# A change to a kernel

A Trainium2 kernel in Tile. Each change is traced through the code before it is run; then its result is given, and at the end why.

## The inputs

From the reference program:

~~~python
D_MODEL = 2048
BATCH = 1
SEQ = 256
DEPTH = 2
N_A_LAYERS = DEPTH // 2
N_B_LAYERS = DEPTH - N_A_LAYERS
MEM_LEN = 256
MEM_HEADS = 4
MEM_HEAD_DIM = 128
MEM_WIDTH = MEM_HEADS * MEM_HEAD_DIM
MIX_WIDTH = D_MODEL
POOL_WIDTH = MIX_WIDTH - MEM_WIDTH
POOL_WINDOWS = (2, 4, 8, 16)
N_POOL_GROUPS = len(POOL_WINDOWS)
POOL_GROUP = POOL_WIDTH // N_POOL_GROUPS
DIFF_HEAD_DIM = 64
DIFF_V_DIM = 2 * DIFF_HEAD_DIM
DIFF_HEADS = POOL_WIDTH // DIFF_V_DIM
DIFF_QK_WIDTH = DIFF_HEADS * DIFF_HEAD_DIM
DIFF_V_WIDTH = DIFF_HEADS * DIFF_V_DIM
KV_WIDTH = 2 * DIFF_QK_WIDTH + DIFF_V_WIDTH
ROPE_THETA = 500000.0
ROPE_DIM = DIFF_HEAD_DIM // 4
D_FF = 4 * D_MODEL
Q_BLOCK = 128
EPS = 1e-6
NEG_INF = -1e30
kernel_name = 'yoco_pool_diffattn_memory_hybrid'
_drawn_inputs = setup_inputs
def setup_inputs(seed: int = 0) -> dict:
    key = jax.random.key(seed)
    ks = jax.random.split(key, 20)
    f32 = jnp.float32
    def nrm(k, shape, scale):
        return jax.random.normal(k, shape, f32) * scale
    def gain(k, shape, noise=0.02):
        return 1.0 + noise * jax.random.normal(k, shape, f32)
    return {
        'x': nrm(ks[0], (BATCH, SEQ, D_MODEL), 1.0),
        'mem': nrm(ks[1], (BATCH, MEM_LEN, D_MODEL), 1.0),
        'mix_norm': gain(ks[2], (DEPTH, D_MODEL)),
        'w_in': nrm(ks[3], (DEPTH, D_MODEL, MIX_WIDTH), D_MODEL ** -0.5),
        'w_out': nrm(ks[4], (DEPTH, MIX_WIDTH, D_MODEL), 0.5 * MIX_WIDTH ** -0.5),
        'mem_norm': gain(ks[5], (DEPTH, D_MODEL)),
        'w_mem_kv': nrm(ks[6], (DEPTH, D_MODEL, 2 * MEM_WIDTH), D_MODEL ** -0.5),
        'mem_q_norm': gain(ks[7], (DEPTH, MEM_HEAD_DIM)),
        'mem_k_norm': gain(ks[8], (DEPTH, MEM_HEAD_DIM)),
        'ffn_norm': gain(ks[9], (DEPTH, D_MODEL)),
        'w_ff1': nrm(ks[10], (DEPTH, D_MODEL, D_FF), D_MODEL ** -0.5),
        'w_ff2': nrm(ks[11], (DEPTH, D_FF, D_MODEL), 0.5 * D_FF ** -0.5),
        'pool_w': nrm(ks[12], (N_A_LAYERS, N_POOL_GROUPS, POOL_GROUP, POOL_GROUP), POOL_GROUP ** -0.5),
        'pool_scale': gain(ks[13], (N_A_LAYERS, POOL_WIDTH), 0.1),
        'kv_norm': gain(ks[14], (D_MODEL,)),
        'w_kv': nrm(ks[15], (D_MODEL, KV_WIDTH), D_MODEL ** -0.5),
        'k_norm': gain(ks[16], (DIFF_HEAD_DIM,)),
        'q_norm': gain(ks[17], (N_B_LAYERS, DIFF_HEAD_DIM)),
        'diff_lambda': nrm(ks[18], (N_B_LAYERS, 4, DIFF_HEAD_DIM), 0.1),
        'subln_norm': gain(ks[19], (N_B_LAYERS, DIFF_V_DIM)),
    }
def setup_inputs(seed=0):
    import zlib
    import numpy as np
    out = dict(_drawn_inputs(seed))
    spreads = {}
    factors = {'mix_norm': 6.318,
     'mem_norm': 8.0,
     'mem_q_norm': 8.0,
     'mem_k_norm': 8.0,
     'ffn_norm': 3.539,
     'kv_norm': 8.0,
     'k_norm': 8.0,
     'q_norm': 8.0,
     'subln_norm': 8.0}
    for name, (base, spread) in spreads.items():
        noise = np.random.default_rng([zlib.crc32(name.encode()), seed]).standard_normal(out[name].shape)
        drawn = base * np.exp(spread * noise) if base else spread * noise
        out[name] = __import__('jax').numpy.asarray(drawn.astype(out[name].dtype))
    for name, factor in factors.items():
        out[name] = (out[name] * factor).astype(out[name].dtype)
    return out
~~~

## The kernel

This version passes the check below. Parts that the changes do not touch are left out, as marked.

~~~python
import math
from contextlib import ExitStack
import numpy as np
import concourse.bass as bass
import concourse.tile as tile
from concourse import mybir
from concourse._compat import with_exitstack
F32 = mybir.dt.float32
F32R = mybir.dt.float32r
BF16 = mybir.dt.bfloat16
AF = mybir.ActivationFunctionType
ALU = mybir.AluOpType
AX = mybir.AxisListType
PSUM = bass.MemoryType.PSUM
P = 128
T = 256
NK = 16
HEADS = 12
EPS = 1e-6
LAM_INIT = 0.8 - 0.6 * math.exp(-0.3)
NH = 725
NBLK = 5800
SLOTS, AHEAD, LOADS, KOFF, RAWS = 6, 3, 3, 2, 4
LAG = 4
CN = 0.5 ** (1.0 / 3.0)
LNC = math.log(CN)
G_MIX, G_MEM, G_FFN, G_KV = 0, 32, 64, 96
G_PS, G_MQ, G_MK, G_QN, G_KN, G_SUB = 112, 124, 126, 128, 129, 130
G_QR, G_KR = 131, 163
NPAR = 195
C_ID, C_MASK, C_COS, C_SIN, C_INV = 0, 128, 256, 288, 320
NCST = 336
NLAM = 256
WIN = (2, 4, 8, 16)
class Nothing:
    def _same(self, *a, **k):
        return self
    __call__ = __getattr__ = __getitem__ = __enter__ = _same
    __add__ = __radd__ = __sub__ = __rsub__ = __mul__ = __rmul__ = __floordiv__ = __neg__ = _same
    def __exit__(self, *a):
        return False
class Plan:
    def __init__(self):
        self.entries = []
        self.npos = 0
        self.jobs = []
        self.slabs = []
        self.whole = set()
    def close(self):
        prep = []
        for job in self.jobs:
            if job[0] == "N" and job[1] // 2 in self.whole:
                if job[1] % 2:
                    continue
                job = ("R", job[1] // 2)
            if job[0] == "S" and job[2] == 0:
                prep.insert(max(0, len(prep) - KOFF), ("K", job[1]))
            prep.append(job)
# ... lines 59 to 62 left out
        for p in prep:
            if p[0] == "K":
                self.loads += [("S", p[1], 0), ("S", p[1], 1)]
            elif p[0] == "N" and p[1] % 2 == 0:
                self.loads.append(("N", p[1] // 2))
            elif p[0] == "R":
                self.loads.append(("N", p[1]))
            self.need[p] = len(self.loads) - 1
        rows = sorted(self.loads, key=lambda r: r[0] == "N" and 8 * r[1] + 8 > self.npos)
        self.row = {r: h for h, r in enumerate(rows)}
        of = {}
        pos = 0
        for what in self.entries:
# ... lines 76 to 80 left out
class Feed:
    def __init__(self, tc, wst, wpool, rows, plan, dry):
        self.tc, self.nc, self.wst, self.wpool, self.rows = tc, tc.nc, wst, wpool, rows
# ... lines 84 to 87 left out
        self.raw = {}
# ... lines 89 to 92 left out
        if not dry:
            self.hi = wpool.tile([P, SLOTS * 512], F32R, name="hi_ring")
            self.lo = wpool.tile([P, SLOTS * 512], F32R, name="lo_ring")
            self.busy = [False] * (SLOTS + 2)
            self.at = 0
    def load(self, upto):
        while self.lp < min(upto, len(self.plan.loads)):
# ... lines 100 to 102 left out
            if r[0] == "N":
                n = min(1024, (self.plan.npos - 8 * r[1]) * P)
                t = self.wpool.tile([P, 1024], F32, tag="raw", bufs=RAWS, name=f"raw{h}")
            else:
                self.turn += 1
                c = self.turn % (3 + len(self.more))
                if c > 2:
                    pool, tag = self.more[c - 3]
                    self.lent[r] = tag
                    t = pool.tile([P, 1024], F32, tag=tag, name=f"slab{h}")
                else:
                    t = self.rows.tile([P, 1024], F32, tag="rows", bufs=3, name=f"slab{h}")
                other = self.plan.row[("S", r[1], 1)]
            step = 512 if self.lp == 0 else 1024
            for c in range(0, n, step):
                m = min(step, n - c)
                self.nc.sync.dma_start(t[:, c : c + m], self.wst[h, :, c : c + m])
            if r[0] == "S" and r[2] == 0:
                self.nc.gpsimd.dma_start(
                    t[:, 512:1024], self.wst[other, :, 512:1024], accum_op=ALU.add
# ... lines 123 to 136 left out
        self.at = a + n
        return a
    def _split(self, job, src, n):
# ... lines 140 to 147 left out
        cast = self.nc.scalar.copy(hi, src)
        if self.pp < 2 or job[0] == "S" and job[2] == 0:
            self.tc.keep_in_program_order(cast)
        self.nc.vector.tensor_sub(lo, src, hi.bitcast(F32))
# ... lines 152 to 157 left out
            if not self._split(p, self.raw[("N", p[1])], 2):
                return False
            del self.raw[("N", p[1])]
            return True
        if p[0] == "N":
            r = ("N", p[1] // 2)
            c = p[1] % 2 * 512
            if not self._split(p, self.raw[r][:, c : c + 512], 1):
                return False
            if c:
                del self.raw[r]
            return True
        ra, rb = self.raw[("S", p[1], 0)], self.raw[("S", p[1], 1)]
        t = ra[:, 0:512]
        if p[0] == "K":
            return True
        src, n = ((ra, 2), (t, 1), (rb, 2), (rb, 2))[p[2]]
        if not self._split(p, src, n):
            return False
        if p[2] == 0:
            sub(t, t, ra[:, 512:1024])
        if p[2] == 2:
            two = rb.rearrange("p (a c) -> p a c", a=2)
            add(two, t.unsqueeze(1).to_broadcast([P, 2, 512]), two)
        if p[2] == 3:
            for r in (("S", p[1], 0), ("S", p[1], 1)):
                del self.raw[r]
                self.lent.pop(r, None)
        return True
    def fill(self, job):
        i = self.plan.where[job]
        while self.pp < min(i + 1 + AHEAD, len(self.plan.prep)):
            if not self._prepare(self.plan.prep[self.pp]):
                assert self.pp > i
                break
            self.pp += 1
    def free(self, job):
        for i in self.split.pop(job)[2]:
            self.busy[i] = False
    def skip(self, what):
        if self.dry:
            self.plan.entries.append(what)
        self.pos += what[4]
    def quad(self, what):
        job = ("N", self.pos // 4)
        if self.dry:
            self.plan.entries.append(what)
            if self.pos % 4 == 0:
                self.plan.jobs.append(job)
                if self.rows_whole:
                    self.plan.whole.add(self.pos // 8)
            return Nothing(), Nothing()
        if self.pos // 8 in self.plan.whole:
            job = ("R", self.pos // 8)
            if self.pos % 8 == 0:
                self.fill(job)
            c = self.pos // 4 % 2 * 512
            return tuple(x[:, c : c + 512] for x in self.split[job][:2])
        if self.pos % 4 == 0:
            self.fill(job)
        return self.split[job][:2]
    def block(self, what):
        hi, lo = self.quad(what)
        s = slice(self.pos % 4 * P, self.pos % 4 * P + P)
        return hi[:, s], lo[:, s]
    def used(self, n=1):
        self.pos += n
        if self.dry:
            self.plan.npos = self.pos
        elif (self.pos - 1) // 8 in self.plan.whole:
            if self.pos % 8 == 0:
                self.free(("R", self.pos // 8 - 1))
        elif self.pos % 4 == 0:
            self.free(("N", self.pos // 4 - 1))
    def slab(self, rows):
        if self.dry:
            self.plan.slabs.append(rows)
        self.slab_no += 1
        return self.slab_no - 1
    def job(self, n, j):
        job = ("S", n, j)
        if self.dry:
            self.plan.jobs.append(job)
            return Nothing(), Nothing()
        self.fill(job)
        return self.split[job][:2]
    def job_used(self, n, j):
        if not self.dry:
            self.free(("S", n, j))
STEPS = (1, 2, 3, 4, 6, 7, 8, 10)
NB = 26
PHASES = (
    ("A", 0, 2), ("B", 0, 6), ("A", 2, 11), ("B", 6, 16), ("A", 11, 21), ("B", 16, 26), ("A", 21, 32)
)
LAST = len(PHASES) - 1
def ffn_plan(tiles):
    ready = {}
    for t, what in enumerate(tiles):
        if what[0] == "f" and what[1] % 2:
            ready[what[1] // 2] = t + LAG
    jobs = [(p, i, j) for p, (_, a, b) in enumerate(PHASES) for i in range(a, b) for j in range(4)]
    items = []
    turns = {}
    phase = since = 0
    for t, what in enumerate(tiles):
        room = 2 if phase == 0 or since < 2 else 4
        if room == 4 and since % 2 and what[0] == "f":
            room = 5
        since += 1
        first = len(items)
        while jobs and room and ready[jobs[0][1]] <= t and jobs[0][0] == phase:
            items.append(("s", *jobs.pop(0)))
            room -= 1
            if not jobs or jobs[0][0] != phase:
                items.append(("end", phase))
                if PHASES[phase][2] == NB:
                    turns = {60 + h: h for h in range(4)}
                phase += 1
                since = 0
                break
        if t in turns:
            assert len(items) - first > 2
            items.insert(first + 2, ("turn", turns[t]))
        items.append(what)
    assert not jobs
    return items
class Halves:
    def __init__(self, parts, n=NK // 2):
        self.parts = parts
        self.n = n
    def __getitem__(self, key):
        p, k, *rest = key
        n = self.n
        if isinstance(k, slice):
            h = k.start // n
            k = slice(k.start - n * h, k.stop - n * h)
        else:
            h, k = divmod(k, n)
        return self.parts[h][(p, k, *rest)]
@with_exitstack
def trunk(ctx: ExitStack, tc: tile.TileContext, *args):
    plan = Plan()
    none = Nothing()
    program(none, none, plan, True, *[none] * len(args))
    plan.close()
    program(ctx, tc, plan, False, *args)
    return plan.order
def program(ctx, tc, plan, dry, xT, memT, par, lam, cst, wst, yT):
    nc = tc.nc
    cp = ctx.enter_context(tc.tile_pool(name="cp", bufs=1))
    sp = ctx.enter_context(tc.tile_pool(name="sp", bufs=1))
    wp = ctx.enter_context(tc.tile_pool(name="wp", bufs=1))
    tp = ctx.enter_context(tc.tile_pool(name="tp", bufs=1))
    vp = ctx.enter_context(tc.tile_pool(name="vp", bufs=1))
    pp = ctx.enter_context(tc.tile_pool(name="pp", bufs=1, space=PSUM))
    dp = ctx.enter_context(tc.tile_pool(name="dp", bufs=1, space=bass.MemoryType.DRAM))
    nc.scalar.preload_act_table_set("natural_log_exp_and_others")
    feed = Feed(tc, wst, wp, tp, plan, dry)
    acc = {}
    pend = {}
    now = [0]
    def at(d, fn, rank=0):
        pend.setdefault(now[0] + d, []).append((rank, fn))
    def tick():
        now[0] += 1
        for _, fn in sorted(pend.pop(now[0], []), key=lambda r: r[0]):
            fn()
    def flush():
        while pend:
            tick()
    def vt(name):
        return vp.tile([P, T], F32, tag="v", bufs=6, name=name)
    def bk(tag, name, shape=(P, 512)):
        return pp.tile(list(shape), F32, tag=tag, bufs=1, name=name)
    turnm = [0]
    def mmt(name):
        turnm[0] += 1
        return bk(f"m{(turnm[0] - 1) % 3}", name)
    def stt(out, a, s, b, op0, op1, **kw):
        nc.vector.scalar_tensor_tensor(out=out, in0=a, scalar=s, in1=b, op0=op0, op1=op1, **kw)
    param = cp.tile([P, NPAR], F32, name="param")
    const = cp.tile([P, NCST - P], F32, name="const")
    def in_halves(name):
        return Halves(
            [sp.tile([P, NK // 2, 512], F32R, tag=f"S2{i}", name=f"{name}{i}") for i in "ab"]
        )
    memraw = sp.tile([P, NK, T], F32, tag="S1", name="memraw")
    def resid_part(i, name):
        return sp.tile([P, 4, T], F32, tag=f"resid{i}", name=name)
    resid = Halves([resid_part(i, f"resid{i}") for i in "abcd"], 4)
    gmem = cp.tile([P, NK], F32, name="gmem")
    nc.scalar.dma_start(gmem, par[:, G_MEM : G_MEM + NK])
    def load_mem(k, n):
        nc.sync.dma_start(memraw[:, k : k + n, :], memT[:, k : k + n, :])
    def load_x(k, n):
        nc.sync.dma_start(resid[:, k : k + n, :], xT[:, k : k + n, :])
    load_mem(0, 1)
    if not dry:
# ... lines 356 to 368 left out
    ones_d = cp.tile([P, P], F32, name="ones_d")
    ones_h = cp.tile([P, 2], F32, name="ones_h")
    eps = cp.tile([P, 1], F32, name="eps")
    lnc = cp.tile([P, 1], F32, name="lnc")
    nc.vector.memset(ones_d, 1.0 / 2048)
    ones_r = cp.tile([P, P], F32R, name="ones_r")
# ... lines 375 to 378 left out
    warm = pp.tile([P, P], F32, tag="st", bufs=1, name="warm")
    for _ in range(9):
        nc.tensor.matmul(warm, ones_d, ones_d, start=True, stop=True)
    def gcol(c):
        return param[:, c : c + 1]
    def rsqrt(out, mean):
        l = vt("rs_l")
        nc.scalar.activation(l, mean, AF.Ln, bias=eps)
        h = vt("rs_h")
        nc.scalar.activation(h, l, AF.Exp, bias=lnc, scale=-0.5)
        t = vt("rs_t")
        nc.scalar.activation(t, h, AF.Square)
        t2 = vt("rs_t2")
        stt(t2, mean, EPS, t, ALU.add, ALU.mult)
        stt(out, t2, 3.0 * CN * CN, h, ALU.subtract, ALU.mult, reverse0=True)
    def rough(lns, n):
        w = [cp.tile([P, 16], F32, tag="w8", bufs=8, name="rc")[:, :n] for _ in range(2)]
        for c, v, kw in lns:
            nc.scalar.activation(w[0][:, c], v, AF.Ln, **kw)
        nc.scalar.activation(w[1], w[0], AF.Exp, bias=lnc, scale=-0.5)
        return w[1]
    def rsqrt_cols(out, v, h=None):
        n = v.shape[-1]
        if h is None:
            h = rough([(slice(0, n), v, {})], n)
        w = [cp.tile([P, 16], F32, tag="w8", bufs=8, name="rc")[:, :n] for _ in range(2)]
        nc.vector.tensor_mul(w[0], h, h)
        nc.vector.tensor_mul(w[1], w[0], v)
        stt(out, w[1], 3.0 * CN * CN, h, ALU.subtract, ALU.mult, reverse0=True)
    def stat(name):
        return pp.tile([P, T], F32, tag="st", bufs=1, name=name)
    def split_gain(dst, src, g):
        nc.scalar.activation(dst[:, 0:T], src, AF.Copy, scale=g)
        stt(dst[:, T : 2 * T], src, g, dst[:, 0:T].bitcast(F32), ALU.mult, ALU.subtract)
    def split_plain(dst, src):
        nc.scalar.copy(dst[:, 0:T], src)
        nc.vector.tensor_sub(dst[:, T : 2 * T], src, dst[:, 0:T].bitcast(F32))
    def a_part(ps, w, l, n, ks, xs, first=True, last=True):
        ks = list(ks)
        i = 0
        while i < len(ks):
# ... lines 420 to 424 left out
            for j, k, hi, lo in two:
                nc.tensor.matmul(ps, hi, xs[:, k, :], start=first and j == 0, stop=False)
            for j, k, hi, lo in two:
                nc.tensor.matmul(
                    ps[:, T : 2 * T], lo, xs[:, k, 0:T], start=False,
                    stop=last and j == len(ks) - 1,
                )
            if feed.pos % 4 == 0:
                tick()
    def c_tile(ps, w, l, n, ks, xs):
        for i, k in enumerate(ks):
            hi, lo = feed.block((w, l, k, n, 1))
            nc.tensor.matmul(ps[:, 0:T], hi, xs[:, k, 0:T], start=i == 0, stop=False)
            nc.tensor.matmul(ps[:, 0:T], hi, xs[:, k, T : 2 * T], start=False, stop=False)
            nc.tensor.matmul(ps[:, 0:T], lo, xs[:, k, 0:T], start=False, stop=i == len(ks) - 1)
            feed.used()
            if feed.pos % 4 == 0:
                tick()
    def wide_step(ps, what, xs, k, i=None, w_first=False):
# ... lines 444 to 449 left out
        for t, j in steps:
            a, b = ((xh[t], hi), (xl[t], hi), (xh[t], lo))[j]
            if not w_first:
                a, b = ((xl[t], hi), (xh[t], hi), (xh[t], lo))[j]
            nc.tensor.matmul(ps[t], a, b, start=i == 0 and j == 0, stop=i == NK - 1 and j == 2)
        feed.used(4)
        tick()
    def b_tile(ps, w, l, c, xs):
# ... lines 458 to 465 left out
        for t in range(2):
            for k, (hi, lo) in zip(last, quads):
                xh, xl = (xs[:, k, o + t * P : o + t * P + P] for o in (0, T))
                for j, (a, b) in enumerate(((xl, hi), (xh, hi), (xh, lo))):
                    nc.tensor.matmul(ps[t], a, b, start=False, stop=k == NK - 1 and j == 2)
        for k in last:
            feed.used(4)
            tick()
    def rstd_from(name):
        st = stat("st_" + name)
        parts = tp.tile([P, 2, T], F32R, tag="rowsq", bufs=1, name="parts")
        split_plain(parts.rearrange("p a t -> p (a t)"), acc[name])
        for i in range(2):
            nc.tensor.matmul(st, ones_r, parts[:, i, :], start=i == 0, stop=i == 1)
        r = vp.tile([P, T], F32, tag="r_" + name, name="r_" + name)
        rsqrt(r, st)
        return r
    def columns(name):
# ... lines 484 to 489 left out
        v = cp.tile([P, 2], F32, tag="m2", bufs=12, name="cv")
        nc.vector.tensor_scalar_add(v, st[:, 0:4].rearrange("p (a b) -> p a b", b=2)[:, :, 0], EPS)
        col = cp.tile([P, 2], F32, tag="c_" + name, name="c_" + name)
        rsqrt_cols(col, v)
        col2 = cp.tile([P, 2], F32, tag="d_" + name, name="d_" + name)
        nc.vector.tensor_mul(col2, col, col)
        return col, col2
    def key_rows(ps, cols, d):
        n = 512 // d
        raw = tp.tile([P, 2, 512], F32, tag="rows", bufs=3, name="krow")
        v = vp.tile([P, 2, n], F32, tag="w16", bufs=6, name="kv")
        for t in range(2):
            nc.scalar.activation(raw[:, t, :], ps[t], AF.Copy, scale=cols[0][:, t : t + 1])
            sq = tp.tile([P, 512], F32, tag="rowsq", bufs=1, name="ksq")
# ... lines 504 to 509 left out
        y = vp.tile([P, 2 * n], F32, tag="w16", bufs=6, name="ky")
# ... lines 511 to 516 left out
    def query_rows(ps, cols, d):
        raw = tp.tile([P, 2, 512], F32, tag="rows", bufs=3, name="qrow")
        n = 512 // d
        v = vp.tile([P, 2 * n], F32, tag="w16", bufs=6, name="qv")
        for t in range(2):
            nc.scalar.copy(raw[:, t, :], ps[t])
            sq = tp.tile([P, 512], F32, tag="rowsq", bufs=1, name="qsq")
# ... lines 524 to 533 left out
    def query_scale(v, cols):
        n = v.shape[-1] // 2
        y = vp.tile([P, 2 * n], F32, tag="y16", bufs=3, name="qy")
        rsqrt_cols(y, v)
        for t in range(2):
            nc.vector.tensor_scalar_mul(
                y[:, n * t : n * t + n], y[:, n * t : n * t + n], cols[0][:, t : t + 1]
            )
        return y
    def rope(raw, tabs):
        rows = raw.rearrange("p t (h d) -> p t h d", d=64)
        c, s = (x.rearrange("p (t d) -> p t d", t=2).unsqueeze(2) for x in tabs)
        a = cp.tile([P, 2, 8, 16], F32, tag="rope_a", bufs=1, name="ra")
        b = vp.tile([P, 2, 8, 16], F32, tag="rope_b", bufs=1, name="rb")
# ... lines 548 to 555 left out
    def rope_tables(g, name):
        tabs = []
        for i, c in enumerate((C_COS, C_SIN)):
            t = cp.tile([P, 32], F32, name=f"{name}{i}")
            gb = param[:, g + 16 * i : g + 16 * i + 16].unsqueeze(1).to_broadcast([P, 2, 16])
            nc.vector.tensor_mul(
                t.rearrange("p (a b) -> p a b", a=2),
                const[:, c - P : c - P + 32].rearrange("p (a b) -> p a b", a=2), gb,
            )
            tabs.append(t)
        return tabs
    def turned(raw, i, tag):
        t4 = bk(tag, "tr", (P, 2, T))
        for c in range(2):
            for t in range(2):
                nc.tensor.transpose(
                    t4[:, c, t * P : t * P + P], raw[:, t, (i + c) * P : (i + c) * P + P], ident
                )
        return t4
    def turn_rows(raw, i, dst, g, tag=None):
        nc.scalar.activation(dst, turned(raw, i, tag or ("o" if i else "t")), AF.Copy, scale=g)
    def turn_split(raw, i, dst, g, tag=None):
        t4 = turned(raw, i, tag or ("o" if i else "t"))
        nc.scalar.activation(dst[0], t4, AF.Copy, scale=g)
        stt(dst[1], t4, g, dst[0].bitcast(F32), ALU.mult, ALU.subtract)
    def flat(x, k):
        return x[:, k : k + 2, :].rearrange("p a t -> p (a t)")
    held = {}
    def mem_query(src, gq, cols):
        q = [vp.tile([P, T], F32R, tag="v", bufs=6, name=f"mq{i}") for i in range(2)]
# ... lines 586 to 589 left out
        y = cp.tile([P, 2], F32, tag="m2", bufs=12, name="mq_y")
        def stats():
            held["sums"] = sums
        def sums(st):
            for t in range(2):
                nc.tensor.matmul(
                    st[:, 2 * t : 2 * t + 2], sq[:, t * P : t * P + P], ones_h,
                    start=True, stop=True,
                )
            return lambda: root(st)
        def root(st):
            v2 = cp.tile([P, 2], F32, tag="m2", bufs=12, name="mq_v")
            nc.vector.tensor_mul(v2, st.rearrange("p (a b) -> p a b", b=2)[:, :, 0], cols[1])
            nc.vector.tensor_scalar_add(v2, v2, EPS)
            def scale():
                rsqrt_cols(y, v2)
                nc.vector.tensor_mul(y, y, cols[0])
            at(2, scale)
# ... lines 608 to 610 left out
    def mem_head(q, y, k, v, e, pT, out, lag, tag, o_tag):
        def scores():
# ... lines 613 to 619 left out
            m = cp.tile([P, 2], F32, tag="m2", bufs=12, name="mm_max")
            nc.vector.tensor_reduce(out=m, in_=s, axis=AX.X, op=ALU.max, negate=True)
            nc.vector.tensor_mul(m, m, y)
            z = cp.tile([P, 2], F32, tag="m2", bufs=12, name="mm_sum")
# ... lines 624 to 628 left out
            def norm():
                zr = cp.tile([P, 2], F32, tag="m2", bufs=12, name="mm_rec")
                nc.vector.reciprocal(zr, z)
                for t in range(2):
                    if o_tag == "o":
                        nc.scalar.activation(
                            e[:, t, :], e[:, t, :], AF.Copy, scale=zr[:, t : t + 1]
                        )
                    else:
                        nc.vector.tensor_scalar_mul(e[:, t, :], e[:, t, :], zr[:, t : t + 1])
            at(2, norm)
        def turn():
            t4 = bk("t", "mt", (P, 2, T))
            for mb in range(2):
                for t in range(2):
                    nc.tensor.transpose(
                        t4[:, mb, t * P : t * P + P], e[:, t, mb * P : mb * P + P], ident
                    )
            nc.scalar.copy(pT[:, 0], t4)
            nc.vector.tensor_sub(pT[:, 1], t4, pT[:, 0].bitcast(F32))
        def pv():
            o = bk(o_tag, "mo", (P, T))
            for mb in range(2):
                for a, b in pairs:
                    nc.tensor.matmul(
                        o, v(mb)[a], pT[:, b, mb, :],
                        start=mb + a + b == 0, stop=mb == 1 and a == 1,
                    )
            nc.scalar.copy(out[:, 0:T], o)
            nc.vector.tensor_sub(out[:, T : 2 * T], o, out[:, 0:T].bitcast(F32))
# ... lines 659 to 661 left out
    def mem_gain(l):
        g = cp.tile([P, 1], F32, tag=f"mqg{l}", name=f"mqg{l}")
        nc.vector.tensor_scalar_mul(g, gcol(G_MQ + l), 128.0 ** -0.5)
        return g
    def add_square(key, src, first, act=False):
        if first:
            acc[key] = vp.tile([P, T], F32, tag="acc", bufs=1, name="acc")
            nc.gpsimd.tensor_mul(acc[key], src, src)
            return
        sq = vt("psq")
        if act:
            nc.scalar.activation(sq, src, AF.Square)
        else:
            nc.gpsimd.tensor_mul(sq, src, src)
        nc.gpsimd.tensor_add(acc[key], acc[key], sq)
    def later_square(n):
        if n == 0:
            acc["x"] = vp.tile([P, T], F32, tag="acc", bufs=1, name="acc")
            nc.scalar.activation(acc["x"], resid[:, 0, :], AF.Square)
            return
        sq = vt("later")
        nc.scalar.activation(sq, resid[:, n, :], AF.Square)
        nc.vector.tensor_add(acc["x"], acc["x"], sq)
    def resid_add(ps, n):
        nc.vector.tensor_add(resid[:, n, :], resid[:, n, :], ps[:, 0:T])
        nc.vector.tensor_add(resid[:, n, :], resid[:, n, :], ps[:, T : 2 * T])
    def resid_done(n, splits, square=True):
        for dst, g in splits:
            split_gain(dst[:, n, :], resid[:, n, :], gcol(g + n))
        if square:
            add_square("x", resid[:, n, :], n == 0)
    def ffn(l, xs, tag, done):
        if l:
            za = in_halves("za1")
        else:
            za = sp.tile([P, NK, 512], F32R, tag="S1", name="za0")
        zb = sp.tile([P, NK, 512], F32R, tag=tag, name=f"zb{l}")
        room = sp.tile([P, 4096], F32, tag="big", name=f"room{l}")
        feed.extra = None if dry else sp.tile([P, 2048], F32R, tag="half", name=f"slot{l}")
        feed.rows_whole = True
        pairs = [room[:, 1024 * j : 1024 * j + 1024] for j in range(3)]
        douts = [room[:, 3072 + 512 * j : 3584 + 512 * j] for j in range(2)]
        r2, r2c = [], []
        banks = []
        downs = [0]
        spots = [x[:, 2 * j : 2 * j + 2, :] for x in (za, zb) for j in range(8)]
        kept = dp.tile([P, NK, T], F32, tag="kept", name=f"kept{l}")
        for j in (2, 3, 0, 1):
            nc.sync.dma_start(kept[:, 4 * j : 4 * j + 4, :], resid.parts[j])
        def reload(tags):
            for i in tags:
                assert f"resid{i}" not in feed.lent.values()
                j = "abcd".index(i)
                resid.parts[j] = resid_part(i, f"resid{i}{l}")
                nc.sync.dma_start(resid.parts[j], kept[:, 4 * j : 4 * j + 4, :])
# ... lines 717 to 719 left out
        def take():
            return spare.pop(0)
        def left(i, what):
            due[i].remove(what)
            if what in "AB" and not {"A", "B"} & set(due[i]):
                spare.append(sat.pop(i))
            if not due[i]:
                spare.append(zat.pop(i))
        def zs(i):
            return spots[zat[i]]
        def z(j):
            return zs(j // 2)[:, j % 2, :]
        def sit(i):
            return spots[sat[i]].rearrange("p a c -> p (a c)")
        def both(i):
            return pairs[i % 3].rearrange("p (a c) -> p a c", a=2)
        def convert(i, late):
# ... lines 737 to 741 left out
            def add():
                nc.vector.tensor_add(u, u, v)
            def relu():
                nc.scalar.activation(u, u, AF.Relu)
            def square():
                nc.scalar.activation(u, u, AF.Square)
            def high():
                zat[i] = take()
                due[i] = ["A"] + (["B"] if i < NB else ["N"] * 8)
                nc.scalar.copy(zs(i)[:, :, 0:T], u)
            def low():
                zz = zs(i)
                nc.vector.tensor_sub(zz[:, :, T : 2 * T], u, zz[:, :, 0:T].bitcast(F32))
            def combine():
                nc.vector.tensor_sub(s3, a21, a11)
                nc.vector.tensor_sub(
                    part[:, 6:8, :], a22.unsqueeze(1).to_broadcast([P, 2, P]), part[:, 1:3, :]
                )
                nc.vector.tensor_sub(s4, a12, s2)
            def sums_high():
                sat[i] = take()
                nc.scalar.copy(sit(i)[:, 0:512].rearrange("p (a c) -> p a c", a=2), sums)
            def sums_low():
                h, l = (sit(i)[:, c : c + 512].rearrange("p (a c) -> p a c", a=2) for c in (0, 512))
                nc.vector.tensor_sub(l, sums, h.bitcast(F32))
# ... lines 767 to 783 left out
        def up_tile(j, ps):
            narrow(ps, "w_ff1", j, list(range(NK)), lambda k: xs[:, k, :])
            if j == 1:
                r2c.append(columns("x")[1])
                r2.append(rstd_from("x"))
                nc.scalar.activation(r2[0], r2[0], AF.Square)
            nc.scalar.copy(pairs[j // 2 % 3][:, 512 * (j % 2) : 512 * (j % 2) + 512], ps)
            if j % 2:
                convert(j // 2, (1, 1, 2, 2, 3, 4, 5, 6) if j == 63 else STEPS)
        def add_down(n, dout):
            d = dout[:, 0:T]
            nc.vector.tensor_add(d, d, dout[:, T : 2 * T])
            nc.vector.tensor_mul(d, d, r2[0])
            nc.vector.tensor_add(resid[:, n, :], resid[:, n, :], d)
        def down_tile(q, n, ps):
            ks = list(range(2 * NB, 4 * NK))
            if l == 1 and q == 3 and n == 7:
                narrow(ps, "w_ff2", n, ks[:-4], z)
                end = mmt("end")
# ... lines 803 to 811 left out
                tick()
                for i in range(NB, 32):
                    left(i, "N")
                rest = douts[(downs[0] + 1) % 2][:, 0:T]
# ... lines 816 to 819 left out
            narrow(ps, "w_ff2", n, ks, z)
            for i in range(NB, 32):
                left(i, "N")
            dout = douts[downs[0] % 2]
            downs[0] += 1
            nc.scalar.copy(dout, ps)
            def add():
                add_down(n, dout)
                if q == 3:
                    done(n)
            at(1, add)
        def bank():
            return pp.tile([P, 512], F32, tag="st", bufs=1, name="x_bank")
# ... lines 833 to 840 left out
            def plain(c, t):
                zk = zs(i)[:, c, :]
                return zk[:, t * P : t * P + P], zk[:, T + t * P : T + t * P + P]
            def summed(c):
                return sit(i)[:, c * P : c * P + P], sit(i)[:, 512 + c * P : 512 + c * P + P]
# ... lines 846 to 851 left out
            def run(j):
                hi, lo = feed.job(n, j)
                for c, (p, a) in enumerate(sides[j]):
                    s = slice(512 * c, 512 * c + 512)
                    (ah, al), ps = a(), banks[p]
                    nc.tensor.matmul(ps, al, hi[:, s], start=i == begin, stop=False)
                    nc.tensor.matmul(ps, ah, hi[:, s], start=False, stop=False)
                    nc.tensor.matmul(ps, ah, lo[:, s], start=False, stop=i == end - 1)
                feed.job_used(n, j)
                if j == 3:
                    left(i, half)
            return run
        def open_banks():
            ms = [f"m{(turnm[0] + i) % 3}" for i in range(3)]
            for p, tag in enumerate((*ms, "n0", "n1", "o", "t")):
                banks.append(bk(tag, f"p{p}"))
        part, turns, fetched = {}, [], []
        def finish_banks(p):
# ... lines 870 to 872 left out
            if p == LAST:
                upp, low = (
                    tp.tile([P, 2, 512], F32, tag="rows", bufs=3, name=f"c_{x}") for x in "ab"
                )
                x0, x2 = upp[:, 0, :], upp[:, 1, :]
            else:
                low = room[:, 3072:4096].rearrange("p (a c) -> p a c", a=2)
                x0 = tp.tile([P, 512], F32, tag="acc2", bufs=1, name="c_x")
                x2 = tp.tile([P, 512], F32, tag="rowsq", bufs=1, name="c_y")
            x3, x1 = low[:, 0, :], low[:, 1, :]
            corners = ((x0, x2), (x3, x1))
            add, sub = nc.vector.tensor_add, nc.vector.tensor_sub
            nc.scalar.copy(x0, p1)
            nc.scalar.copy(x1, p5)
            sub(x2, x0, p6)
            add(x3, x2, p7)
            add(x0, x0, p2)
            add(x2, x2, x1)
            add(x2, x2, p3)
            add(x1, x1, x3)
            add(x3, x3, p4)
            whole = end == (32 if half == "A" else NB)
            sides = ((x0, 0), (x2, 1), (low, slice(2, 4)))
            old = part.pop(half, None) if p < LAST else None
            def scale():
                for side, t in ((x0, 0), (x2, 0), (low, 1)):
                    grown = nc.scalar.activation(
                        side, side, AF.Copy, scale=r2c[0][:, t : t + 1]
                    )
                    if not dry:
                        tc.keep_in_program_order(grown)
            def gather():
                for side, c in sides:
                    nc.gpsimd.dma_start(side, old[:, c, :], accum_op=ALU.add)
            def park():
                for side, c in sides:
                    nc.sync.dma_start(part[half][:, c, :], side)
            def turn(h):
                c = 2 * h + 8 * (half == "A")
                t4 = bk(("t", "o", "n0", "n1")[h] if half == "A" else "st", "ct", (P, 2, T))
                for e in range(2):
                    n = (2 * h + e) // 4
                    w = (2 * h + e) % 4 * P
                    for t in range(2):
                        nc.tensor.transpose(
                            t4[:, e, t * P : t * P + P], corners[t][n][:, w : w + P], ident
                        )
                sums = nc.vector.tensor_add(resid[:, c : c + 2, :], resid[:, c : c + 2, :], t4)
                if not dry:
                    tc.keep_in_program_order(sums)
                if half == "A":
                    done(c)
                    done(c + 1)
            if p == LAST:
                for t, side in enumerate((upp, low)):
                    stt(
                        side, side, r2c[0][:, t : t + 1], fetched[t].bitcast(F32),
                        ALU.mult, ALU.add,
                    )
                for h in range(4):
                    at(7 + h, lambda h=h: turn(h))
                return
            if old is not None:
                at(10, gather)
            if not whole:
                part[half] = dp.tile([P, 4, 512], F32, tag=f"part{half}{begin}", name=f"part{l}{p}")
                at(6 if old is None else 17, park)
                if p == LAST - 2:
                    at(15, scale)
                return
            at(15, scale)
            turns.append(turn)
        tiles = [("f", j) for j in range(4 * NK)] + [("d", 3, n) for n in range(8)]
        items = ffn_plan(tiles)
        ups = items.index(("d", 3, 0))
        while items[ups - 1][0] != "f":
            ups -= 1
        runs = {}
        ends = [None]
        def go(some):
            for at_, what in some:
                if what[0] == "s":
                    p, i, j = what[1:]
                    if not banks:
                        open_banks()
                    if (p, i) not in runs:
                        runs[p, i] = slab_jobs(p, i)
                    runs[p, i](j)
                    if at_ < first_down and at_ >= ups:
                        tick()
                    if (p, i, j) == (LAST - 1, NB - 2, 3):
                        feed.more = feed.more[2:]
                    if (p, i, j) == (LAST, 23, 3):
                        reload("ab")
                    if (p, i, j) == (LAST, 28, 3):
                        feed.more = []
                        for t in range(2):
                            fetched.append(spots[take()])
                            nc.sync.dma_start(
                                fetched[t].bitcast(F32), part["A"][:, 2 * t : 2 * t + 2, :]
                            )
                    if (p, i, j) == (LAST, 31, 1):
                        reload("cd")
                    continue
                if what[0] == "turn":
                    turns[0](what[1])
                    continue
                if what[0] == "end":
                    finish_banks(what[1])
                    ends[0] = True
                    continue
                if at_ == len(items) - 3:
                    feed.extra = None
                ps = bank() if banks or ends[0] else mmt("ff")
                ends[0] = None
                if what[0] == "f":
                    up_tile(what[1], ps)
                else:
                    feed.rows_whole = False
                    down_tile(*what[1:], ps)
        first_down = items.index(("d", 3, 0))
        items = list(enumerate(items))
        go(items[:ups])
        def last():
            go(items[ups:])
            feed.rows_whole = False
        return last, first_down - ups + 4 * (32 - NB)
    big = sp.tile([P, 4096], F32, tag="big", name="big0")
    half = sp.tile([P, 2048], F32R, tag="half", name="half0")
    ups = [big[:, i * 816 : i * 816 + 816].rearrange("p (c t) -> p c t", c=3) for i in range(2)]
    sbs = [
        big[:, 1632 + i * 816 : 1632 + i * 816 + 816].rearrange("p (c t) -> p c t", c=3)
        for i in range(2)
    ]
    ebuf = big[:, 3264:3776].rearrange("p (a t) -> p a t", a=2)
    for u in ups:
        nc.vector.memset(u[:, :, 0:16], 0.0)
    mems = sp.tile([P, NK, 512], F32R, tag="S0", name="mems0")
    xs = in_halves("xs0")
    def mem_chunk(k):
        split_gain(mems[:, k, :], memraw[:, k, :], gmem[:, k : k + 1])
    def x_chunk(k):
        split_gain(xs[:, k, :], resid[:, k, :], gcol(G_MIX + k))
    def two_squares(key, src, k):
        two = src[:, k : k + 2, :].rearrange("p a t -> p (a t)")
        if k == 0:
            acc[key] = tp.tile([P, 2 * T], F32, tag="acc2", bufs=1, name="acc2")
            nc.scalar.activation(acc[key], two, AF.Square)
            return
        sq = tp.tile([P, 512], F32, tag="rowsq", bufs=1, name="sq2")
        nc.scalar.activation(sq, two, AF.Square)
        nc.vector.tensor_add(acc[key], acc[key], sq)
        if k == NK - 2:
            both, acc[key] = acc[key], vp.tile([P, T], F32, tag="acc", bufs=1, name="acc")
            nc.vector.tensor_add(acc[key], both[:, 0:T], both[:, T : 2 * T])
    mem_chunk(0)
    kps = [mmt("mk0") for _ in range(2)]
    vps = [bk(f"n{i}", "mv0") for i in range(2)]
    mem_c = []
    for k in range(NK):
        if 1 <= k < NK - 1:
            mem_chunk(k + 1)
        if k % 2 == 0 and k + 7 < NK:
            load_mem(k + 7, min(2, NK - k - 7))
        if k % 2 == 1:
            load_x(k - 1, 2)
        if k == 11:
            nc.sync.dma_start(const[:, 0:P], cst[:, 0:P])
            nc.sync.dma_start(const[:, P:], cst[:, 2 * P :])
        if k % 2 == 0 and k >= 2:
            two_squares("mem", memraw, k - 2)
        if k >= 6:
            x_chunk(k - 6)
        wide_step(kps, ("w_mem_kv", 0, k, 0, 4), mems, k, w_first=k < 2)
        wide_step(vps, ("w_mem_kv", 0, k, 1, 4), mems, k, w_first=k < 2)
        if k == 0:
            mem_chunk(1)
    two_squares("mem", memraw, NK - 2)
    mem_c.extend(columns("mem"))
    pooled = sp.tile([P, NK, 512], F32R, tag="S1", name="pooled")
    mrow = key_rows(kps, mem_c, P)
    mk = half.rearrange("p (b h t) -> p b h t", b=2, h=4)
    mk = [mk[:, b] for b in range(2)]
    for i in range(2):
        at(8, lambda i=i: turn_split(mrow, 2 * i, [x[:, 2 * i : 2 * i + 2, :] for x in mk], gcol(G_MK)))
    mv = [tp.tile([P, 2, 512], F32R, tag="rows", bufs=3, name="mv0"), pooled[:, 12:14, :]]
# ... lines 1059 to 1062 left out
    cat = sp.tile([P, NK, 512], F32R, tag="S0", name="cat0")
# ... lines 1064 to 1066 left out
    ld = cp.tile([P, 2], F32, tag="m2", bufs=12, name="ld")
# ... lines 1068 to 1071 left out
    le = cp.tile([P, 2], F32, tag="m2", bufs=12, name="le")
    nc.scalar.activation(le, ld, AF.Exp)
    nlam = cp.tile([P, 1], F32, name="nlam")
# ... lines 1075 to 1090 left out
    mq0 = [
        tp.tile([P, 4, T], F32R, tag="rows", bufs=3, name="mq0"),
# ... lines 1093 to 1127 left out
        def mean():
            stt(res, cur[:, :, 16:], 1.0 / w, up[:, :, 16:], ALU.mult, ALU.subtract)
            inv = const[:, C_INV - P : C_INV - P + w].unsqueeze(1).to_broadcast([P, 3, w])
            nc.vector.tensor_mul(res[:, :, 0:w], cur[:, :, 16 : 16 + w], inv)
            nc.vector.tensor_sub(res[:, :, 0:w], res[:, :, 0:w], up[:, :, 16 : 16 + w])
# ... lines 1133 to 1170 left out
    def last_group():
        group_w(0)
        flush()
# ... lines 1174 to 1179 left out
    def mem_again(p):
        mraw[p] = wp.tile([P, 4, T], F32, tag="raw", bufs=RAWS, name="memraw1")
        nc.sync.dma_start(mraw[p], memT[:, 4 * p : 4 * p + 4, :])
    def mem_ring(k):
        if k == 0:
            mraw["ring"] = sp.tile([P, 4, 512], F32R, tag="half", name="mring")
        split_gain(mraw["ring"][:, k % 4, :], mraw[k // 4][:, k % 4, :], gcol(G_MEM + 16 + k))
# ... lines 1187 to 1195 left out
    x_mx = sp.tile([P, NK, 512], F32R, tag="S0", name="x_mx")
# ... lines 1197 to 1200 left out
    kv = sp.tile([P, 4096], F32, tag="big", name="big1")
# ... lines 1202 to 1219 left out
    mv1 = tp.tile([P, 2, 512], F32, tag="rows", bufs=3, name="mv1")
    for t in range(2):
        nc.scalar.activation(mv1[:, t, :], vps[t], AF.Copy, scale=mem_c[0][:, t : t + 1])
    cat1 = sp.tile([P, NK, 512], F32R, tag="S1", name="cat1")
    halves = (slice(0, 64), slice(64, 128))
    def turn_keys(rows, i, chunk):
        t4 = turned(rows, i, "o" if i else "t")
        m, h = chunk // 6, 2 * (chunk % 6)
        for g, r in enumerate(halves):
            high, low = (
                cat1[x, h + g : h + g + 3 : 2, m * T : m * T + T] for x in (r, halves[1 - g])
            )
            nc.scalar.activation(high, t4[r], AF.Copy, scale=gcol(G_KN)[r])
            stt(low, t4[r], gcol(G_KN)[r], high.bitcast(F32), ALU.mult, ALU.subtract)
    ktab = rope_tables(G_KR, "krope")
    qtab = rope_tables(G_QR, "qrope")
    qcol = cp.tile([P, 1], F32, name="qcol")
    nc.vector.tensor_scalar_mul(qcol, gcol(G_QN), 0.125)
    def pair_of_banks(c, name):
        if c % 2:
            return [bk(f"n{i}", name) for i in range(2)]
        return [mmt(name) for _ in range(2)]
# ... lines 1242 to 1244 left out
        rows = key_rows(ps, c1, 64)
# ... lines 1246 to 1258 left out
    att = sp.tile([P, 4096], F32, tag="S2a", name="att")
    off = [0]
    def carve(n):
        off[0] += n
        return att[:, off[0] - n : off[0]]
# ... lines 1264 to 1267 left out
    mkv = sp.tile([P, 2, 2, 1024], F32R, tag="S2b", name="mkv")
    pT1 = []
    def split_mem(i, src):
        for c in (0, 512):
            hi, lo = (mkv[:, i, b, c : c + 512] for b in range(2))
            nc.scalar.copy(hi, src[:, c : c + 512])
            nc.vector.tensor_sub(lo, src[:, c : c + 512], hi.bitcast(F32))
        if i:
            pT1.append(tp.tile([P, 2, 2, T], F32R, tag="rows", bufs=3, name="pT1"))
# ... lines 1277 to 1281 left out
    qodd = sp.tile([P, 4, 512], F32R, tag="half", name="qodd")
# ... lines 1283 to 1290 left out
    def turn_queries(rows, i, block, spot):
# ... lines 1292 to 1308 left out
        both = wp.tile([P, 2, 512], F32R, tag="raw", bufs=RAWS, name="both")
# ... lines 1310 to 1316 left out
    gsub = cp.tile([P, 1], F32, name="gsub")
    nc.vector.tensor_scalar_mul(gsub, gcol(G_SUB), 1.0 - LAM_INIT)
    idb = cp.tile([P, P], BF16, name="idb")
    nc.vector.tensor_copy(idb, ident)
    mkb = cp.tile([P, P], BF16, name="mkb")
# ... lines 1322 to 1324 left out
    def diff_head(h, q, y, lag):
# ... lines 1326 to 1328 left out
        ez = vp.tile([P, 2], F32, tag="m4", bufs=6, name="ez")
        def scores():
# ... lines 1331 to 1344 left out
            mx = vp.tile([P, 4], F32, tag="m4", bufs=6, name="mx")
            z = vp.tile([P, 4], F32, tag="m4", bufs=6, name="z")
# ... lines 1347 to 1357 left out
            def norm():
                z0, z1 = (z.rearrange("p (t m) -> p t m", m=2)[:, :, m] for m in range(2))
                zr = cp.tile([P, 2], F32, tag="m2", bufs=12, name="zr")
                nc.vector.reciprocal(zr, z1)
                zl = cp.tile([P, 2], F32, tag="m2", bufs=12, name="zl")
                stt(zl, z0, nlam, zr, ALU.mult, ALU.mult)
                for t, e, dst in ((1, e1, a[:, P : P + T]), (0, e0, a[:, 0:P])):
                    stt(dst, e[:, 1, :], zl[:, t : t + 1], e[:, 0, :], ALU.mult, ALU.add)
                stt(ez, z0, EPS, z0, ALU.mult, ALU.mult)
            at(1, norm)
        def turn():
            dt = bk("t", "dt")
            sums = held.pop("sums", None)
            root = sums(dt[:, 384:388]) if sums else None
            for i in range(3):
                nc.tensor.transpose(dt[:, i * P : i * P + P], a[:, i * P : i * P + P], ident)
            nc.scalar.copy(aT, dt[:, 0:384])
            if root:
                root()
        osb = []
        def pv():
# ... lines 1379 to 1383 left out
            ss = cp.tile([P, 2], F32, tag="m2", bufs=12, name="o_ss")
# ... lines 1385 to 1393 left out
            def norm():
                v = cp.tile([P, 2], F32, tag="m2", bufs=12, name="o_v")
                stt(v, ss, 1.0 / P, ez, ALU.mult, ALU.add)
                yo = cp.tile([P, 2], F32, tag="m2", bufs=12, name="o_y")
                rsqrt_cols(yo, v, h2)
                x = vt("osb").rearrange("p (a b) -> p a b", a=2)
                for t in range(2):
                    nc.vector.tensor_scalar_mul(x[:, t, :], o[:, t, :], yo[:, t : t + 1])
                osb.append(x)
            at(1, norm)
        def back():
            f = bk("st", "o_t", (P, T))
            for t in range(2):
                nc.tensor.transpose(f[:, t * P : t * P + P], osb[0][:, t, :], ident)
            split_gain(cat1[:, h, :], f, gsub)
# ... lines 1409 to 1415 left out
        rows, v = query_rows(ps, c1, 64)
# ... lines 1417 to 1439 left out
    fx1 = sp.tile([P, NK, 512], F32R, tag="S0", name="fx1")
# ... lines 1441 to 1488 left out
    for c, rows, g in ((G_QN, G_QR, a["q_norm"][0]), (G_KN, G_KR, a["k_norm"])):
# ... lines 1490 to 1495 left out
def kernel(**inputs):
# ... lines 1497 to 1499 left out
    def chunks(v):
        return np.ascontiguousarray(v.reshape(T, NK, P).transpose(2, 1, 0))
# ... lines 1502 to 1509 left out
    args = [
        nc.dram_tensor(n, v.shape, mybir.dt.from_np(v.dtype), kind="ExternalInput").ap()
        for n, v in arrays.items()
    ]
    args.append(nc.dram_tensor("in_w", (NH, P, 1024), F32, kind="ExternalInput").ap())
    args.append(nc.dram_tensor("out_y", (P, NK, T), F32, kind="ExternalOutput").ap())
# ... lines 1516 to 1535 left out
~~~

## The check

Each version is built for the chip and then run in the instruction-level simulator with its race detector on. The run must end, and the outputs must be finite and agree with the reference within bounds. A version can fail by a data race, a semaphore race, a deadlock, NaN or inf, wrong values, a read of memory that it has not written, or a refusal by the build. The simulator fills memory that was never written with NaN and refuses most reads of bytes that still belong to an earlier tile. Tile gives a tile its slot at its first write; tiles of one tag take their slots in the order in which the code first writes them, while other ready work may be reordered; a deadlock over slots is found when the kernel is built.

## Change 1, to the kernel above

~~~diff
--- before.py
+++ after.py
@@ -245,9 +245,9 @@
         if not self.dry:
             self.free(("S", n, j))
 STEPS = (1, 2, 3, 4, 6, 7, 8, 10)
-NB = 26
+NB = 24
 PHASES = (
-    ("A", 0, 2), ("B", 0, 6), ("A", 2, 11), ("B", 6, 16), ("A", 11, 21), ("B", 16, 26), ("A", 21, 32)
+    ("A", 0, 2), ("B", 0, 5), ("A", 2, 10), ("B", 5, 16), ("A", 10, 20), ("B", 16, 24), ("A", 20, 32)
 )
 LAST = len(PHASES) - 1
 def ffn_plan(tiles):
@@ -261,8 +261,6 @@
     phase = since = 0
     for t, what in enumerate(tiles):
         room = 2 if phase == 0 or since < 2 else 4
-        if room == 4 and since % 2 and what[0] == "f":
-            room = 5
         since += 1
         first = len(items)
         while jobs and room and ready[jobs[0][1]] <= t and jobs[0][0] == phase:
~~~

### Trace

1. The diff, hunk by hunk.
 - `NB` goes from 26 to 24. It touches `due[i]`, the down range `ks = range(2 * NB, 64)`, the test `PHASES[phase][2] == NB` and the marker `(LAST - 1, NB - 2, 3)`.
 - `PHASES` gets new bounds. It touches slab order, PSUM bank groups, parked partial sums and the literal markers (LAST,23,3), (LAST,28,3), (LAST,31,1).
 - `room = 5` is removed, which changes how many slab jobs precede each tile in `ffn_plan`.

2. Coverage. A ranges are 0-2, 2-10, 10-20, 20-32; B ranges are 0-5, 5-16, 16-24. Each half is contiguous, and B ends at NB. Down tiles take k from 48 to 63, which is pairs 24..31. Every pair has exactly one B-side or narrow consumer, so the arithmetic cover closes.

3. `ffn_plan` by hand; `ready[i] = 2i + 5`.
 - Phase 0: tiles t=5..8, two jobs each.
 - Phase 1 (20 jobs): running totals 2, 4, 8, 12, 16, 20 at t=9..14.
 - Phase 2 (32 jobs): t=15..23; i=9 is ready at 23.
 - Phase 3 (44 jobs): t=24..35; i=15 is ready at 35.
 - Phase 4 (40 jobs): t=36..46.
 - Phase 5 (32 jobs): t=47..55. Its end bound is 24 = NB, so `turns = {60 + h: h ...}` is set.
 - Phase 6 (48 jobs): totals 2, 4, 8, 12, 16 at t=56..60, ending at t=68.

 There are 72 tiles, so `assert not jobs` holds. At t=60..63 four jobs are queued, so `assert len(items) - first > 2` holds.

4. Do the 16 `spots` run out? A live pair holds one `zat` and one `sat` spot. During tile 56 pairs 20..27 are live, which is at most 16; pair 20 leaves at t=57 and 21 at t=58, before pair 28 takes its first spot during tile 58. At t=48 pair 16 leaves before pair 23 takes its spots. Around t=65 there are eight z spots, about three sums and two `fetched`, thirteen in all. The setup of `spare` is left out, but the count fits the list.

5. Where do the literal markers land? All of (5,22,3), (6,23,3), (6,28,3) and (6,31,1) exist. `reload("ab")` follows (6,23,3). In phase 6, i=23 is now the fourth pair, jobs 12..15, so all four of its jobs fall at t=60.

6. The turn at t=60 is placed by `items.insert(first + 2, ("turn", turns[t]))`. The items of t=60 are therefore: s(6,23,0), s(6,23,1), turn 0, s(6,23,2), s(6,23,3), f60. Does turn 0 need what the reload creates?
 B's `turn(0)` has c=0 and runs `nc.vector.tensor_add(resid[:, c : c + 2, :], resid[:, c : c + 2, :], t4)`. `Halves` maps index 0 to `resid.parts[0]`. The replacement `resid.parts[j] = resid_part(...)` happens only after s(6,23,3), two items later. So turn 0 names the old `resida` tile.

7. Was that order different before? Phase 6 began at A 21 with the room of 5: totals 2, 4, 8, 13 at t=56..59. Pair 23 was jobs 8..11, so the reload came at t=59, ahead of the turn. The change reverses the pair.

8. What has happened to the old `resida` slot by then? `kept` received a copy of every part at the start of `ffn`. `load` allocates slabs with `pool, tag = self.more[c - 3]` and notes `self.lent[r] = tag`. `reload` asserts that `resid{i}` is not in `feed.lent.values()`, and `feed.more[2:]` withdraws the first two loans before `reload("ab")`. So the `resid` tags are lent to slabs during the earlier phases. The assignment of `feed.more` is left out, but these lines show its purpose.

9. Follow the slot. `sp` has `bufs=1`, so a slab in tag `resida` can be first written only after the old residual tile is released, and that release waits for all its accessors, now including turn 0's add. That add needs `t4`, transposed from the phase 5 corners, which `finish_banks` takes from the banks after all phase 5 matmuls. Those matmuls, and earlier ones on the same tensor queue, consume the slabs lent into `resida`. Slab write waits on turn 0; turn 0 waits on slab matmuls: a cycle.

10. Does the loan withdrawal break it? It occurs after (5,22,3), so only later slabs avoid the tag; earlier lent slabs remain in the cycle. Without any loan, `reload` would fetch `kept` without the sum and lose chunks 0 and 1, a value fault. The loan makes the slot cycle come first.

11. Forecast: the slot cycle is fixed by program order rather than by timing and appears while Tile allocates slots, before any simulation. Lost sums rank second. The forecast is a deadlock at build.

Verdict before the run: it deadlocks (chance of passing: 4 in 100).

### Result

The version deadlocked.

~~~text
DeadlockException: Deadlock detected!
Tile slab99_2822 (needed by I-2823, InstDMACopy from kernel.py::119) is waiting for a slot of tag 'resida' of pool 'sp' (bufs=1); all of that tag's slots are held by resida_81.
Tile slab119_3324 (needed by I-3325, InstDMACopy from kernel.py::119) is waiting for a slot of tag 'residb' of pool 'sp' (bufs=1); all of that tag's slots are held by slab100_2873.
Tile slab120_3330 (needed by I-3331, InstDMACopy from kernel.py::119) is waiting for a slot of tag 'residc' of pool 'sp' (bufs=1); all of that tag's slots are held by slab105_2974.
Tile slab123_3407 (needed by I-3408, InstDMACopy from kernel.py::119) is waiting for a slot of tag 'residd' of pool 'sp' (bufs=1); all of that tag's slots are held by slab106_3010.
Tile cat1_8748 (needed by I-9849, InstMemset from kernel.py::1288) is waiting for a slot of tag 'S1' of pool 'sp' (bufs=1); all of that tag's slots are held by za0_2624.
Tile slab124_3413 (needed by I-3414, InstDMACopy from kernel.py::119) is waiting for a slot of tag 'rows' of pool 'tp' (bufs=3); all of that tag's slots are held by slab111_3104, slab112_3152, slab115_3223.
Tile raw118_3322 (needed by I-3323, InstDMACopy from kernel.py::119) is waiting for a slot of tag 'raw' of pool 'wp' (bufs=4); all of that tag's slots are held by raw109_3071, raw113_3182, raw114_3221, raw117_3257.
If the tiles on a line above must be live at the same time, raise bufs= for their tag or give some of them another tag.
  line 1514, in kernel: with tile.TileContext(nc) as tc:
~~~

## Trying a fix

Steps 6 to 9 found it: turn 0 precedes `reload("ab")`, so resida_81 stays held while slab99 waits for `resida`. The literal 23 missed the new phase start 20. The reload must follow the third pair, 22, at t=59, as 23 did from 21.

~~~diff
--- before.py
+++ after.py
@@ -961,5 +961,5 @@
                     if (p, i, j) == (LAST - 1, NB - 2, 3):
                         feed.more = feed.more[2:]
-                    if (p, i, j) == (LAST, 23, 3):
+                    if (p, i, j) == (LAST, PHASES[LAST][1] + 2, 3):
                         reload("ab")
                     if (p, i, j) == (LAST, 28, 3):
~~~

Twelve jobs end at t=59, so the reload after (6,22,3) comes before all four turns at t=60..63, which then add into the reloaded parts. The loan withdrawal after (5,22,3) still precedes it by four pairs, as before, so the `lent` assertion should hold. Row count also balances: four fewer slab loads per layer, four more narrow rows. The left-out loan and spare setup leaves some risk of a second slot or timing fault. Chance of passing: 86 in 100.

The patched version passed the check.

The run confirms that a reload tied to `PHASES[LAST][1] + 2` clears the build deadlock and passes the simulated check; the patched version was not run on a chip. The patch cures the fault. Turn 0's add now waits for the reload's DMA, as it did before the change; the patch adds no other dependency. It gives up nothing of the change. The other literal markers, 28 and 31, and the base 60 in `turns` still have to be recounted when the bounds move.

## Why change 1 failed

The rule comes from Tile's slot handling: a tile cannot hand over its slot while one of its accesses still waits for work that needs its tag's next tenant. `turns` is fixed to tile numbers and the reload to a slab job, and nothing in the code ties the two. Before the change, phase 6 began at pair 21 and the room of 5 helped bring the reload to tile 59, one tile ahead of the first turn.

On a chip. The build stops while the instructions are being ordered, so no program exists and nothing reaches a chip.

The trace in hindsight. The forecast was right, and by the real cause. Step 6 decided it: the item order of tile 60, turn 0 ahead of `s(6,23,3)`. Step 9 turned that into the slot cycle, and the message confirms the holder.

Step 3's phase ends and step 7's old order hold when recounted.

Steps 4, 8 and 9 rested on left-out setup of `spare` and `feed.more`. The result settles that slabs are lent into the `resid` tags; that the phase 5 matmuls come after those that read the waiting slab remains likely. The patch moves only the reload, and the version then builds, so turn 0's use of the old `resida` tile is what closed the cycle. Step 10's lost sums are counterfactual and were not run; the patched version reloads before turn 0, so it lacks that fault.

To carry over. When phase bounds or per-tile room change, recompute which tile each hard-coded job marker falls on, and compare it with events pinned to tile numbers. For a tag with `bufs=1`, check that no use of a tile depends on work that needs its tag's next tenant; a use that the code writes after a reload names the new tile, and one written before it still holds the old slot.
